# A change to a kernel

A Trainium2 kernel in raw Bass. Each change is traced through the code before it is run; then its result is given, and at the end why.

## The inputs

From the reference program:

~~~python
D_MODEL = 1024
BATCH = 1
SEQ = 256
DEPTH = 2
GRID_W = 64
CTX_LEN = 256
N_HEADS = 8
Q_LORA = 256
KV_LORA = 128
QK_NOPE = 64
QK_ROPE = 32
V_HEAD = 64
ATT_WIDTH = N_HEADS * V_HEAD
ATT_SCALE = (QK_NOPE + QK_ROPE) ** -0.5
ROPE_BASE = 10000.0
Q_BLOCK = 128
FOURIER_WIDTH = 256
POOL_WINDOWS = (2, 4, 8, 16)
POOL_GROUP = 64
POOL_WIDTH = POOL_GROUP * len(POOL_WINDOWS)
N_BRANCH = 3
IN_WIDTH = Q_LORA + KV_LORA + QK_ROPE + FOURIER_WIDTH + POOL_WIDTH + N_BRANCH * D_MODEL
SPLITS = (Q_LORA, Q_LORA + KV_LORA, Q_LORA + KV_LORA + QK_ROPE,
          Q_LORA + KV_LORA + QK_ROPE + FOURIER_WIDTH,
          Q_LORA + KV_LORA + QK_ROPE + FOURIER_WIDTH + POOL_WIDTH)
PEER_HEADS = 8
N_KEYS = 128
N_EXPERTS = N_KEYS * N_KEYS
PEER_QDIM = 256
PEER_TOPK = 16
TOKEN_BLOCK = 128
EPS = 1e-6
DEPTH_2 = 1
HEAD_DIM = 64
ATT_WIDTH_2 = D_MODEL // 2
RWKV_WIDTH = D_MODEL - ATT_WIDTH_2
ATT_HEADS = ATT_WIDTH_2 // HEAD_DIM
RWKV_HEADS = RWKV_WIDTH // HEAD_DIM
AAA_LORA = 64
def setup_inputs(seed=0):
    out = dict(first_inputs(seed))
    for name, value in second_inputs(seed + 1).items():
        if name != "x":
            out[name + "_2"] = value
    return out
def setup_inputs(seed=0):
    import zlib
    import numpy as np
    out = dict(_drawn_inputs(seed))
    spreads = {}
    factors = {'ctx': 3.729,
     'b_mod': 3.685,
     'norm1_g': 5.989,
     'norm2_g': 4.273,
     'b_gate': 8.0,
     'q_norm_g': 8.0,
     'kv_norm_g': 8.0,
     'pool_scale': 7.913,
     'final_g': 2.793,
     'norm1_g_2': 4.937,
     'q_norm_g_2': 8.0,
     'k_norm_g_2': 8.0,
     'w_decay_up_2': 7.856,
     'k_k_2': 5.664,
     'k_a_2': 4.375,
     'lnx_g_2': 8.0,
     'lnx_b_2': 33.274,
     'norm2_g_2': 8.0,
     'peer_w_query_2': 3.573,
     'peer_sub_keys1_2': 3.729,
     'peer_sub_keys2_2': 3.695,
     'peer_u_2': 4.027,
     'peer_v_2': 3.595}
    for name, (base, spread) in spreads.items():
        noise = np.random.default_rng([zlib.crc32(name.encode()), seed]).standard_normal(out[name].shape)
        drawn = base * np.exp(spread * noise) if base else spread * noise
        out[name] = __import__('jax').numpy.asarray(drawn.astype(out[name].dtype))
    for name, factor in factors.items():
        out[name] = (out[name] * factor).astype(out[name].dtype)
    return out
~~~

## The kernel

This version passes the check below. Parts that the changes do not touch are left out, as marked.

~~~python
import math
import numpy as np
import concourse.bass as bass
import concourse.mybir as mybir
from contextlib import ExitStack
F32 = mybir.dt.float32
U32 = mybir.dt.uint32
I32 = mybir.dt.int32
ALU = mybir.AluOpType
ACT = mybir.ActivationFunctionType
AX = mybir.AxisListType.X
M, AD, SU = ALU.mult, ALU.add, ALU.subtract
# ... lines 13 to 18 left out
def const_tables():
# ... lines 20 to 54 left out
    sel = np.zeros((4, 128, 128))
    for q in range(4):
        sel[q, i, 32 * q + s] = 1.0
    c["sel"] = sel.transpose(1, 0, 2)
    c["selT"] = sel.transpose(2, 0, 1)
# ... lines 60 to 63 left out
GROUP2 = ("dist", "lcnt", "tri", "msk", "sel", "selT", "hblk")
WIDTH = {"zeros": 16, "ident": 128, "iota": 16, "cos": 512, "sin": 512, "pool": 2048, "rcos": 32, "rsin": 32,
         "dist": 512, "lcnt": 512, "tri": 512, "msk": 1024, "sel": 512, "selT": 512, "hblk": 8}
# ... lines 67 to 84 left out
class Mem:
    def __init__(self, arena, *ranges):
        self.arena, self.free = arena, [list(r) for r in ranges]
    def __call__(self, *shape, dt=F32):
# ... lines 89 to 97 left out
        if dt is not F32:
# ... lines 99 to 103 left out
class Walk:
    def __init__(self, e, K):
        self.e, self.K, self.S = e, K, K.S
        self.got, self.put, self.known, self.latest, self.before = {}, {}, {}, None, None
# ... lines 108 to 116 left out
    def wait_ge(self, sem, value):
        if value > self.known.get(sem.name, 0):
            self.e.wait_ge(sem, value)
            self.known[sem.name] = value
# ... lines 121 to 123 left out
    def inc(self, sem, n=1):
        self.put[sem.name] = self.put.get(sem.name, 0) + n
        self.before, self.latest = self.latest, (sem, self.put[sem.name])
        return sem, n
# ... lines 128 to 134 left out
        self.K.marks[name] = self.latest
    def bank(self, ring=None):
# ... lines 137 to 140 left out
        return Bank(i, self.uses[i], self.K.psum[:, 512 * i:512 * i + 512])
    def vacant(self, b):
        return self.S.free[b.i], b.n - 1
    def full(self, b):
        return self.S.full[b.i], b.n
    def drained(self, b):
        return self.S.free[b.i], b.n
    def fill(self, b):
        self.before, self.latest = self.latest, (self.S.full[b.i], b.n)
        return self.S.full[b.i], 1
    def drain(self, b):
        self.before, self.latest = self.latest, (self.S.free[b.i], b.n)
# ... lines 153 to 163 left out
    def weave(self, front, back, rate, rings=("front", "back"), slots=(None, None), done=()):
        ring, slot = self.ring, self.slot
        done, owed, hold, steps, left = set(done), 0.0, 0, 0, True
# ... lines 167 to 172 left out
        while True:
# ... lines 174 to 180 left out
            while left and ((need and need not in done) or (owed >= 1.0 and steps >= hold)):
# ... lines 182 to 184 left out
                if said == "end":
                    left = False
# ... lines 187 to 191 left out
            assert not need or need in done or not left, need
        while left:
            left = unit() != "end"
# ... lines 195 to 248 left out
    def qkv(self, l, t, z, m, QT=None, KT=None, VV=None):
        yield from self.units_of(3 * ((QT is not None) + (KT is not None)))
# ... lines 251 to 311 left out
    def steps(self, bf, bt):
# ... lines 313 to 317 left out
    def main(self):
        K, A, NB = self.K, self.K.A, self.K.NB
# ... lines 320 to 458 left out
        self.weave(x_second(), self.modsum(K.H2R, vectors), 0.5, rings=("most", "few"), slots=("two", "third"))
# ... lines 460 to 498 left out
        def preps(bt):
            for d in range(2):
                yield from self.prep(bt % 2, d, chunks_of(bt, d))
# ... lines 502 to 504 left out
        for bt in range(4):
            self.weave(self.steps(bt % 2, bt), preps(bt + 1) if bt < 3 else iter(()), 2.25, rings=("step", "prep"))
# ... lines 507 to 536 left out
def pairs(a):
    return a.rearrange("p g h v -> p (g h v)")
# ... lines 539 to 544 left out
def chunks_of(bt, d):
    return [2 * bt, 2 * bt + 1] if d == 0 else [7 - 2 * bt, 6 - 2 * bt]
class Vector(Walk):
    def tt(self, o, a, b, op, inc=None, free=False):
# ... lines 549 to 551 left out
    def ts(self, o, a, s1, s2, op0, op1, inc=None, free=False):
        if not free:
            self.follow(inc)
        if s2 is None:
# ... lines 556 to 558 left out
    def stt(self, o, a, s, b, op0, op1, inc=None, free=False, accum=None):
# ... lines 560 to 562 left out
    def copy(self, o, a, inc=None):
        self.follow(inc)
        self.e.tensor_copy(o, a).then_inc(*(inc or self.inc(self.S.vec)))
    def red(self, o, a, op, inc=None):
        self.follow(inc)
        self.e.tensor_reduce(o, a, AX, op).then_inc(*(inc or self.inc(self.S.vec)))
    def recip(self, o, a, inc=None):
        self.follow(inc)
        self.e.reciprocal(o, a).then_inc(*(inc or self.inc(self.S.vec)))
    def memset(self, o, v, inc=None):
# ... lines 573 to 578 left out
        K, S = self.K, self.S
# ... lines 580 to 583 left out
        self.tt(K.svb, K.svb, K.cv, M, inc=self.inc(S.silu))
# ... lines 585 to 588 left out
        K, S = self.K, self.S
# ... lines 590 to 601 left out
        K = self.K
# ... lines 603 to 609 left out
        K, S = self.K, self.S
# ... lines 611 to 623 left out
    def modsum(self, at, vectors):
        K, S = self.K, self.S
        bias, md = K.arena[0:1, at:at + 512], K.arena[0:1, at + 512:at + 1024]
        acc = [K.arena[:, at + 1024 + 512 * a:at + 1536 + 512 * a] for a in range(2)]
        made = []
# ... lines 629 to 641 left out
        def finish(n):
            b = made[n]
# ... lines 644 to 650 left out
        for n in range(len(vectors)):
            part(n, 0)
            yield
            if n:
                made.append(self.bank())
# ... lines 656 to 661 left out
        made.append(self.bank())
# ... lines 663 to 670 left out
        S = self.S
# ... lines 672 to 676 left out
        K, S = self.K, self.S
# ... lines 678 to 703 left out
        K = self.K
# ... lines 705 to 714 left out
    def qkv(self, l, t, z, m, QT=None, KT=None, VV=None):
        K, S = self.K, self.S
        n = t % 2
        parts = ([(0, 256)] if QT is not None else []) + ([(256, 128)] if KT is not None else [])
# ... lines 719 to 724 left out
        if QT is not None:
# ... lines 726 to 737 left out
        if KT is not None:
# ... lines 739 to 744 left out
            kr = z[:, 384:416]
            if t < 2:
                self.rope(kr.rearrange("p (h a s e) -> p h a s e", h=1, a=2, s=2), 1, t, m)
# ... lines 748 to 750 left out
            self.copy(kt3[:, :, 64:96], kr.unsqueeze(1).to_broadcast([128, 8, 32]), inc=self.inc(S.k_ready))
# ... lines 752 to 756 left out
        K, S = self.K, self.S
# ... lines 758 to 789 left out
    def spread(self, l, PL, FT, z, cz, pz):
        K = self.K
# ... lines 792 to 803 left out
        for g in range(4):
            r = slice(64 * (g % 2), 64 * (g % 2) + 64)
# ... lines 806 to 859 left out
        S = self.S
# ... lines 861 to 867 left out
    def top16(self, v, ix, src, tmp, b=None):
        e, S, n = self.e, self.S, len(v)
# ... lines 870 to 890 left out
        for j in range(n):
            self.wait_ge(*step[j])
            last = b is not None and j == n - 1
            e.max_index(ix[j][:, 8:16], v[j][:, 8:16], tmp[j]).then_inc(*(self.drain(b) if last else self.inc(S.vec)))
        yield
    def peer_pick(self, l, t, m, ha, hb):
        K, S = self.K, self.S
        SV, SI, SF, CA, TS_, TP, TI, TF, ES = (m[k] for k in ("SV", "SI", "SF", "CA", "TS", "TP", "TI", "TF", "ES"))
        n = hb - ha
        hs, h2 = slice(ha, hb), slice(2 * ha, 2 * hb)
# ... lines 901 to 925 left out
        ks = slice(16 * ha, 16 * hb)
# ... lines 927 to 938 left out
    def gather(self, tiles, tables, gelu, rows):
        K, S = self.K, self.S
        base, total = self.base, NEXT * len(tiles)
        for s in range(total + LAG):
# ... lines 943 to 951 left out
            if s >= GK + 1 and (s - 1) % GK == 0 and s - 1 <= total:
                n_, g = divmod((s - 1) // GK - 1, NEXT // GK)
                ks = slice(GK * g, GK * g + GK)
# ... lines 955 to 984 left out
        K, S = self.K, self.S
# ... lines 986 to 996 left out
        K, S = self.K, self.S
# ... lines 998 to 1011 left out
        K, S = self.K, self.S
        x, h, rs = K.XR[:, t, :], K.H2[:, t, :], K.small[:, t:t + 1]
        self.norm_scale(rs, D)
        self.stt(x, x, rs, K.final_g, M, M, inc=self.inc(S.final_x))
# ... lines 1016 to 1018 left out
        self.tt(h, h, self.sh, AD, inc=self.inc(S.modulated))
# ... lines 1020 to 1032 left out
    def shift(self, j):
        K = self.K
        n, o = (512, 512 * j) if j < 6 else (256, 3072)
        r = slice(o - 1536, o - 1536 + n)
# ... lines 1037 to 1048 left out
        K, S = self.K, self.S
# ... lines 1050 to 1098 left out
        K, S = self.K, self.S
# ... lines 1100 to 1150 left out
    def prep(self, bf, d, chunks):
        K, S = self.K, self.S
# ... lines 1153 to 1163 left out
        self.tt(Q, K.ident.unsqueeze(1).to_broadcast([128, 4, 128]), Mt, SU, inc=self.inc(S.inverse0))
# ... lines 1165 to 1172 left out
        masked(self.bank(), ((3 - d, q["rb"]),))
        self.bank()
        masked(self.bank(), ((3 - d, q["rk"]),))
# ... lines 1176 to 1184 left out
        for ci in range(2):
            b = self.bank()
            self.wait_ge(*self.full(b))
            self.tt(q["ve"][:, 2 * ci:2 * ci + 2, :].rearrange("p g (h v) -> p g h v", h=4), groups(b.ap), K.hb4, M, inc=self.drain(b))
# ... lines 1189 to 1191 left out
        self.tt(Q, Q, units4(b.ap), SU, inc=self.drain(b))
# ... lines 1193 to 1196 left out
        self.memset(self.K.ST, 0.0, inc=self.inc(self.S.state))
        yield
    def steps(self, bf, bt):
        K, S = self.K, self.S
        for ci in range(2):
            for d in range(2):
                b = self.bank()
                self.wait_ge(*self.full(b))
                self.tt(K.UE[d], groups(b.ap), K.hbn4, M, inc=self.drain(b))
                yield
            for d in range(2):
                pr, c = slice(64 * d, 64 * d + 64), chunks_of(bt, d)[ci]
                b2, b3 = self.bank(), self.bank()
                self.wait_ge(*self.full(b2))
                self.tt(K.ST[pr, :], K.ST[pr, :], b2.ap[pr, :], AD, inc=self.drain(b2))
                pc = K.PI[pr, c, :, 31 if d == 0 else 0]
                self.tt(heads(K.ST[pr, :]), heads(K.ST[pr, :]), pc.unsqueeze(2).to_broadcast([64, 8, 64]), M, inc=self.inc(S.state))
                self.wait_ge(*self.full(b3))
                self.tt(K.YE[d], groups(b3.ap), K.hb4, M, inc=self.drain(b3))
                yield
    def close(self):
        K, S = self.K, self.S
        s8, rows = K.small[:, 40:48], K.rows2
        for t in range(2):
            self.wait_ge((S.summed0, S.summed1)[t], 1)
            y = K.psum[:, 512 * (6 + t):512 * (6 + t) + 512]
# ... lines 1223 to 1238 left out
class Tensor(Walk):
    zs, rows_of = {}, {}
    def mm(self, o, l, r, start, stop):
        return self.e.matmul(o, l, r, start=start, stop=stop)
    def turn4(self, b, src, fill=True):
        n = len(src)
        for i, (o, x) in enumerate(src):
            ins = self.e.transpose(o, x, self.K.ident)
            if i == n - 1 and fill:
                ins.then_inc(*self.fill(b))
# ... lines 1249 to 1254 left out
    def modvec(self, l, at, js):
        K = self.K
        m, c0 = (2, 0) if l < 2 else (1, 2)
        for j in js:
# ... lines 1259 to 1265 left out
            i.then_inc(*self.fill(b))
# ... lines 1267 to 1269 left out
    def modsum(self, at, vectors):
        K, S = self.K, self.S
        def total(n):
# ... lines 1273 to 1275 left out
            self.mm(b.ap[0:1, :], K.small[:, 57:58], K.arena[:, at + 1024 + 512 * (n % 2):at + 1536 + 512 * (n % 2)], True, True).then_inc(*self.fill(b))
# ... lines 1277 to 1290 left out
        K, S = self.K, self.S
# ... lines 1292 to 1297 left out
    def modcols(self, at, cols, j):
        K = self.K
# ... lines 1300 to 1305 left out
        ins.then_inc(*self.fill(b))
        yield
    def modulate(self, l, g, i0, who, HT):
        K, S = self.K, self.S
# ... lines 1310 to 1320 left out
    def tok_major(self, l, c0, n, dst, HTs):
# ... lines 1322 to 1324 left out
        for i in range(2 * len(HTs)):
# ... lines 1326 to 1330 left out
            ins.then_inc(*self.fill(b))
# ... lines 1332 to 1342 left out
    def qkv(self, l, t, z, m, QT=None, KT=None, VV=None):
        S, sq, n = self.S, self.sq, t % 2
        parts = ([(0, 2)] if QT is not None else []) + ([(256, 1)] if KT is not None else [])
# ... lines 1346 to 1353 left out
        if QT is not None:
            self.wait_ge(*self.drained(bq))
            for j in range(2):
# ... lines 1357 to 1360 left out
                i.then_inc(*self.fill(bj))
# ... lines 1362 to 1372 left out
        if KT is not None:
            self.wait_ge(*self.drained(b))
            for j in range(2):
                bj = self.bank()
                self.wait_ge(*self.vacant(bj))
                self.mm(bj.ap, m["CK"], sq.ukv[:, 512 * j:512 * j + 512], True, True).then_inc(*self.fill(bj))
# ... lines 1379 to 1386 left out
    def attend(self, nk, bufs, QT, kvs, AT):
        PB, PT, at = bufs
        inner, out = Ring(self.ring.ids[:-1]), Ring(self.ring.ids[-1:])
        def scores(t, h):
# ... lines 1391 to 1394 left out
            ins.then_inc(*self.fill(b))
# ... lines 1396 to 1399 left out
        def values(t, h, bs, ab):
# ... lines 1401 to 1410 left out
            if h == 7:
                ins.then_inc(*self.fill(ab))
# ... lines 1413 to 1427 left out
    def spread(self, l, PL, FT, z, cz, pz):
        K, sq = self.K, self.sq
        turned = []
        for f, km in enumerate((K.kcos, K.ksin)):
            for c in range(2):
# ... lines 1433 to 1436 left out
                i.then_inc(*self.fill(b))
# ... lines 1438 to 1441 left out
        for c in range(2):
# ... lines 1443 to 1449 left out
            i.then_inc(*self.fill(b))
            yield
        pooled = []
        for g in range(4):
# ... lines 1454 to 1457 left out
            i.then_inc(*self.fill(b))
            pooled.append(b)
            yield
        for g in range(4):
            r = slice(64 * (g % 2), 64 * (g % 2) + 64)
# ... lines 1463 to 1465 left out
            self.mm(b.ap[r, 0:256], sq.grp[:, g, :], pz[:, g, :], True, True).then_inc(*self.fill(b))
        self.small_done()
        yield
    def gates(self, l, srcs, MX, gs, ty, HT):
        for j in range(8):
# ... lines 1471 to 1473 left out
            for i in range(3):
# ... lines 1475 to 1479 left out
                ins.then_inc(*self.fill(b))
# ... lines 1481 to 1490 left out
                ins.then_inc(*self.fill(b))
# ... lines 1492 to 1494 left out
    def gate_first(self, l, MX, ga, ty, AT):
# ... lines 1496 to 1498 left out
        for j in range(8):
# ... lines 1500 to 1503 left out
            i.then_inc(*self.fill(b))
# ... lines 1505 to 1507 left out
    def project(self, l, who, MX, ty):
        self.row()
        for c in range(2):
# ... lines 1511 to 1513 left out
            for i in range(2):
# ... lines 1515 to 1518 left out
                ins.then_inc(*self.fill(b))
# ... lines 1520 to 1522 left out
    def peer_q(self, l, t, m, HT, QA):
        S = self.S
        for blk in range(4):
# ... lines 1526 to 1528 left out
            for j in range(4):
# ... lines 1530 to 1533 left out
                i.then_inc(*self.fill(b))
# ... lines 1535 to 1541 left out
    def peer_first(self, l, t, QA, blk):
        K = self.K
# ... lines 1544 to 1550 left out
        ins.then_inc(*self.fill(b))
# ... lines 1552 to 1567 left out
        K, S = self.K, self.S
# ... lines 1569 to 1594 left out
        K, S = self.K, self.S
# ... lines 1596 to 1604 left out
    def z_block(self, t, j):
        K = self.K
# ... lines 1607 to 1617 left out
        ins.then_inc(*self.fill(b))
# ... lines 1619 to 1621 left out
    def shift(self, j):
        K = self.K
        n, o = (512, 512 * j) if j < 6 else (256, 3072)
        self.wait_ge(*self.drained(self.zs[1, j]))
        for t in range(2):
# ... lines 1627 to 1632 left out
            ins.then_inc(*self.fill(bp))
# ... lines 1634 to 1637 left out
            ins.then_inc(*self.fill(bn))
        yield
    def attend2(self):
        K, S = self.K, self.S
# ... lines 1642 to 1651 left out
        def scores(t, h):
            b = self.bank(inner)
            self.wait_ge(*self.vacant(b))
            self.mm(b.ap[:, 0:256], K.QT2[0:64, h, 128 * t:128 * t + 128], K.KT2[0:64, h, :], True, True).then_inc(*self.fill(b))
# ... lines 1656 to 1658 left out
        def values(t, h, ab):
# ... lines 1660 to 1668 left out
            if h == 7:
                ins.then_inc(*self.fill(ab))
# ... lines 1671 to 1680 left out
    def recur(self):
        K, S = self.K, self.S
        for t in range(2):
# ... lines 1684 to 1692 left out
            self.mm(b.ap, K.LTT[:, 2, :], K.LW[:, 4, :], True, True).then_inc(*self.fill(b))
            for d in range(2):
                yield
                for i in (0, 1):
                    b = self.bank()
                    self.wait_ge(*self.vacant(b))
                    self.mm(b.ap, K.LTT[0:64, i, :], K.LW[0:64, 2 * i + d, :], True, True).then_inc(*self.fill(b))
# ... lines 1700 to 1702 left out
            for hf in range(2):
                for i0 in (0, 2):
# ... lines 1705 to 1710 left out
                    ins.then_inc(*self.fill(b))
                    yield
                if hf == 0:
                    self.wait_ge(*self.next(S.keys_made))
                for srcs in ((K.KK, K.KK), K.KKA, K.KD, (r_, r_)):
                    b = self.bank()
                    self.wait_ge(*self.vacant(b))
                    for d in range(2):
                        for i in range(4):
                            h = 4 * hf + i
                            ins = self.mm(b.ap[64 * d:64 * d + 64, 128 * i:128 * i + 128], srcs[d][:, 64 * h:64 * h + 64], K.ident, True, True)
                    ins.then_inc(*self.fill(b))
                    yield
    def prep(self, bf, d, chunks):
        K, S = self.K, self.S
        L, Mt, L2, M2, L4, M4, L8, Q, LO = K.TMP
        q = K.PD[bf][d]
        pr = slice(64 * d, 64 * d + 64)
        units = [(c, g) for c in chunks for g in range(2)]
        def gram(l, r):
            b = self.bank()
            self.wait_ge(*self.vacant(b))
            for n, (c, g) in enumerate(units):
                i = self.mm(b.ap[:, 128 * n:128 * n + 128], part(l, d, c, g), part(r, d, c, g), True, True)
            i.then_inc(*self.fill(b))
            return b
        def prod(l, r, rows=slice(0, 128)):
            b = self.bank()
            self.wait_ge(*self.vacant(b))
            for n in range(4):
                i = self.mm(b.ap[rows, 128 * n:128 * n + 128], l[:, n, :], r[:, n, :], True, True)
            i.then_inc(*self.fill(b))
            return b
        def turned(w):
            b = self.bank()
            self.wait_ge(*self.vacant(b))
            for n, (c, g) in enumerate(units):
                i = self.mm(b.ap[:, 64 * n:64 * n + 64], part(w, d, c, g), K.ident[pr, 64 * d:64 * d + 64], True, True)
            i.then_inc(*self.fill(b))
            return b
        b1, b2 = gram(K.AL, K.BE), gram(K.BE, K.AL)
        yield
        self.wait_ge(*self.drained(b1))
        self.wait_ge(*self.drained(b2))
        b3, b4 = prod(Mt, L), prod(L, Mt)
        yield
        gram(K.AL, K.KA)
        self.wait_ge(*self.drained(b3))
        self.wait_ge(*self.drained(b4))
        b5, b6 = prod(M2, L2), prod(L2, M2)
        yield
        gram(K.BE, K.RO)
        self.wait_ge(*self.drained(b5))
        self.wait_ge(*self.drained(b6))
        b7 = prod(M4, L4)
        bk = gram(K.KA, K.RO)
        yield
        self.wait_ge(*self.next(S.inverse0))
        rows_ = [K.AL, K.BE, K.KA]
        for l, bl in ((L2, None), (L4, None), (L8, b7)):
            if bl:
                self.wait_ge(*self.drained(bl))
            bq = prod(l, Q)
            bt = turned(rows_.pop())
            yield
            self.wait_ge(*self.drained(bq))
        bx = prod(LO, Q)
        by = self.bank()
        self.wait_ge(*self.vacant(by))
        self.turn4(by, [(by.ap[:, 128 * n:128 * n + 128], Q[:, n, :]) for n in range(4)])
        for c in chunks:
            b = self.bank()
            self.wait_ge(*self.vacant(b))
            self.mm(b.ap, K.selT[:, c % 4, :], K.Z2[:, c // 4, 2560:3072], True, True).then_inc(*self.fill(b))
        yield
        self.wait_ge(*self.drained(bx))
        self.wait_ge(*self.drained(by))
        bq = prod(M2, L2)
        self.wait_ge(*self.drained(bq))
        self.wait_ge(*self.drained(bt))
        prod(K.AR, Q, rows=pr)
        self.last_prep = prod(K.LK, Q)
# ... lines 1793 to 1799 stand in the diff
        self.wait_ge(*self.drained(self.last_prep))
        for ci in range(2):
            made = []
            for d in range(2):
                q, pr = K.PD[bf][d], slice(64 * d, 64 * d + 64)
                b = self.bank()
                self.wait_ge(*self.vacant(b))
                self.wait_ge(S.state, max(1, self.states + d))
                for g in range(2):
                    n, cs = 2 * ci + g, slice(256 * g, 256 * g + 256)
                    self.mm(b.ap[:, cs], K.TA[bf][pr, n, :], K.ST[pr, cs], True, False)
# ... lines 1811 to 1843 stand in the diff
            self.wait_ge(*self.next(S.mixed))
            for j in range(2):
                b = self.bank()
                self.wait_ge(*self.vacant(b))
                self.turn4(b, [(b.ap[:, 128 * i:128 * i + 128], K.MIX[:, t, 512 * j + 128 * i:512 * j + 128 * i + 128]) for i in range(4)])
            yield
class Scalar(Walk):
    def act(self, o, i, f, inc=None, scale=1.0, bias=0.0, accum=None, free=False):
        if not free:
            self.follow(inc)
        self.e.activation(o, i, f, bias=bias, scale=scale, accum_out=accum).then_inc(*(inc or self.inc(self.S.act)))
    def evict(self, b, o, i, scale=1.0):
        self.wait_ge(*self.full(b))
        self.act(o, i, ACT.Copy, scale=scale, inc=self.drain(b))
    def fence(self):
        K, S = self.K, self.S
        self.act(K.token_s, K.token_s2, ACT.Copy, inc=self.inc(S.fence_scalar))
        self.wait_ge(*self.next(S.fence_vector))
    def take_row(self, src, stored=False):
        n, buf, there = self.row()
        if n >= 4:
            self.wait_ge(*self.K.marks["row", n - 4])
        if stored:
            for i in range(2):
                self.wait_ge(self.S.mod_out[i], self.put[self.S.mod_out[i].name])
        latest = self.latest
        self.e.dma_start(buf, src.partition_broadcast(128)).then_inc(*self.inc(self.S.row[n % 4], 16))
        self.latest = latest
        return n, buf, there
    def take_mod(self, l, who, i):
        return self.take_row(self.K.modd[2 * l + who, 1024 * i:1024 * i + 1024], True)
    def begin(self):
        K, S = self.K, self.S
        for t in range(2):
            self.e.dma_start(K.XR[:, t, :], K.A["x"][0, 128 * t:128 * t + 128, :]).then_inc(S.x_in, 16)
        for t in range(2):
            self.e.dma_start(K.CR[:, t, :], K.A["ctx"][0, 128 * t:128 * t + 128, :]).then_inc(S.x_in, 16)
        self.e.dma_start(K.cols2, K.A["cols"].rearrange("l p n -> p l n")).then_inc(S.x_in, 16)
        self.wait_ge(*self.next(S.const_in, 32))
        self.act(K.token_s2, K.ident[:, 0:1], ACT.Copy)
        self.act(K.svb, K.cv, ACT.Sigmoid, inc=self.inc(S.silu_sig))
        self.wait_ge(*self.next(S.x_in, 16 * 5))
    def tables(self):
        K, S = self.K, self.S
        self.e.dma_start(K.KC, K.A["k1"]).then_inc(S.tables_in, 16)
        self.e.dma_start(K.KE, K.A["keysT"][0]).then_inc(S.tables_in, 16)
    def tables_there(self):
        self.wait_ge(*self.next(self.S.tables_in, 32))
    def normed(self, t, HT):
        K, S = self.K, self.S
        self.norm_scale(self.X(t), K.small[:, t:t + 1], K.H2[:, t, :])
        for j in range(2):
            b = self.bank()
            self.evict(b, HT[:, 4 * j:4 * j + 4, 128 * (t % 2):128 * (t % 2) + 128], b.ap.rearrange("p (i n) -> p i n", n=128))
            yield
    def modcols(self, at, cols, j):
        self.bank()
        yield
    def modvec(self, l, at, js):
        K, S = self.K, self.S
        m = 2 if l < 2 else 1
        for j in js:
            md = K.arena[0:m, at + 1024 + 512 * (j % 2):at + 1536 + 512 * (j % 2)]
            b = self.bank()
            self.wait_ge(*self.drained(b))
            latest = self.latest
            self.e.dma_start(K.modd[2 * l:2 * l + m, 512 * j:512 * j + 512], md).then_inc(*self.inc(S.mod_out[j % 2], 16))
            self.latest = latest
            yield
    def modsum(self, at, vectors):
        K, S = self.K, self.S
        def store(n, b):
            l, j = vectors[n]
            self.wait_ge(*self.drained(b))
            latest = self.latest
            self.e.dma_start(K.modd[2 * l:2 * l + 1, 512 * j:512 * j + 512], K.arena[0:1, at + 512:at + 1024]).then_inc(*self.inc(S.mod_out[n % 2], 16))
            self.latest = latest
        for n in range(len(vectors)):
            yield
            if n:
# ... lines 1924 to 1936 left out
        S = self.S
        self.act(junk, x, ACT.Square, accum=o, inc=self.inc(S.norm_squares))
        self.wait_ge(*self.next(S.norm_mean))
        self.act(o, o, ACT.Sqrt, inc=self.inc(S.norm_root))
    def modulate(self, l, g, i0, who, HT):
        K, S = self.K, self.S
# ... lines 1943 to 1960 left out
    def qkv(self, l, t, z, m, QT=None, KT=None, VV=None):
        K, n = self.K, t % 2
        parts = ([(0, 256, 24, 2)] if QT is not None else []) + ([(256, 128, 26, 1)] if KT is not None else [])
# ... lines 1964 to 1976 left out
        for dst in (QT, KT):
            if dst is not None:
# ... lines 1979 to 1984 left out
        K, S = self.K, self.S
# ... lines 1986 to 2029 left out
        K = self.K
# ... lines 2031 to 2072 left out
        K, S = self.K, self.S
# ... lines 2074 to 2077 left out
        self.act(gt, gt, ACT.Exp, inc=self.inc(S.gate_exp))
# ... lines 2079 to 2083 left out
    def gather(self, tiles, tables, gelu, rows):
        K, S = self.K, self.S
        base, total = self.base, NEXT * len(tiles)
        for s in range(total + LAG):
            n, k = divmod(s, NEXT)
            yield (tiles[n], k // 32) if s < total and k % 32 == 0 else None
            if s >= GK and s % GK == 0 and s <= total:
                n_, g = divmod(s // GK - 1, NEXT // GK)
                ks = slice(GK * g, GK * g + GK)
# ... lines 2093 to 2115 left out
        K, S = self.K, self.S
# ... lines 2117 to 2123 left out
        K, S = self.K, self.S
# ... lines 2125 to 2146 left out
        K, S = self.K, self.S
# ... lines 2148 to 2180 left out
        K, S = self.K, self.S
# ... lines 2182 to 2221 left out
    def prep(self, bf, d, chunks):
        K = self.K
        L, Mt, L2, M2, L4, M4, L8, Q, LO = K.TMP
        q = K.PD[bf][d]
        pr = slice(64 * d, 64 * d + 64)
# ... lines 2227 to 2243 left out
        for dst in (q["kr"], q["br"], K.AR):
# ... lines 2245 to 2255 left out
        self.evict(b, K.TA[bf][pr, :, :], units4(b.ap[pr, :]))
# ... lines 2257 to 2260 left out
    def steps(self, bf, bt):
        for ci in range(2):
# ... lines 2263 to 2270 left out
        K, S = self.K, self.S
# ... lines 2272 to 2279 left out
class Pool(Walk):
    def modsum(self, at, vectors):
        K, A, S = self.K, self.K.A, self.S
        self.settled()
        for n, (l, j) in enumerate(vectors):
            cs = slice(512 * j, 512 * j + 512)
            rows = (A["w_mod"][l] if l < 2 else A["ada_w_2"][0])[:, cs].rearrange("(p k) n -> p k n", k=8)
# ... lines 2287 to 2295 left out
            self.e.dma_start(K.arena[0:1, at:at + 512], biases[0, cs].partition_broadcast(1)).then_inc(S.sum_bias, 16)
# ... lines 2297 to 2299 left out
        K, S = self.K, self.S
# ... lines 2301 to 2326 left out
class Sync(Walk):
# ... lines 2328 to 2336 left out
        K, S = self.K, self.S
        self.e.dma_start(K.K0, K.A["k0"]).then_inc(S.const_in, 16)
        self.e.dma_start(K.cv, K.A["cvec"].rearrange("p (k n) -> p k n", n=3)).then_inc(S.const_in, 16)
    def modvec(self, l, at, js):
        K, A, S = self.K, self.K.A, self.S
# ... lines 2342 to 2346 left out
        for j in js:
            cs = slice(512 * j, 512 * j + 512)
            if j > 1:
                self.wait_ge(*K.marks["bias", l, j - 2])
            self.e.dma_start(K.arena[0:m, at + 512 * (j % 2):at + 512 * (j % 2) + 512],
                             biases[0, cs].partition_broadcast(m)).then_inc(S.bias_in[j % 2], 16)
            self.fetch(self.load(), lambda a: a.rearrange("p (k n) -> p k n", n=512), src[:, cs].rearrange("(p k) n -> p k n", k=8))
# ... lines 2354 to 2393 left out
        K, A, S = self.K, self.K.A, self.S
# ... lines 2395 to 2400 left out
        K, A, S = self.K, self.K.A, self.S
# ... lines 2402 to 2416 left out
        K, A, S = self.K, self.K.A, self.S
# ... lines 2418 to 2423 left out
        K, S = self.K, self.S
# ... lines 2425 to 2435 left out
def memory(nc, ctx, K):
    K.NB = NB = 53200
    K.arena = arena = ctx.enter_context(nc.sbuf_tensor("arena", [128, NB], F32))
    K.psum = ctx.enter_context(nc.psum_tensor("ps", [128, 4096], F32))
    K.modd = nc.dram_tensor("mod_scratch", (5, 6144), F32, kind="Internal").ap()
    keep = Mem(arena, (0, NB))
    here = lambda: keep.free[0][0]
    K.XR, K.CR = keep(2, D), keep(2, D)
    K.K0 = keep(160)
    K.ident, K.iota = K.K0[:, 16:144], K.K0[:, 144:160]
    K.before, K.after = K.K0[:, 15:143], K.K0[:, 17:145]
    K.small = keep(64)
    K.token_v, K.token_s, K.token_s2 = (K.small[0:1, 60 + i:61 + i] for i in range(3))
    K.token_s2 = K.small[:, 62:63]
    K.token_s = K.small[:, 61:62]
    K.cv, K.svb, K.cols2 = keep(8, 3), keep(8, 3), keep(2, 37)
    K.KE = keep(2048)
# ... lines 2453 to 2455 left out
    K.wbuf = [keep(4096) for _ in range(2)]
    K.BCR = BCR = here()
    K.rowbuf = [keep(D) for _ in range(4)]
    K.H2R = H2R = here()
    K.H2 = keep(4, D)
    K.EI, K.GT = keep(4, 128, dt=I32), keep(4, 128)
    K.GR = GR = here()
    K.BG, K.GR2 = GR + 9728, GR + 4096
    K.wbuf.append(arena[:, GR:GR + 4096])
    gm = Mem(arena, (GR, K.BG))
    K.ds, K.us = [gm(D) for _ in range(ND)], [gm(D) for _ in range(NU)]
    K.dg, K.AA, K.AW = [gm(128) for _ in range(4)], [gm(128) for _ in range(2)], [gm(128) for _ in range(2)]
    K.tpb = gm(512)
    K.HP, K.ap, K.av = K.psum[:, 0:1024], K.psum[:, 1024:1536], K.psum[:, 1536:2048]
    K.routed_at = [(0, 32, 64), (0,), (0, 32, 64), (0,)]
# ... lines 2471 to 2476 left out
    K.KC, c = consts(GROUP1)
    K.kcos, K.ksin = (c[k].rearrange("p (k n) -> p k n", n=256) for k in ("cos", "sin"))
    K.kpool = c["pool"].rearrange("p (g k n) -> p g k n", g=4, k=2)
    K.krc, K.krs = (c[k].rearrange("p (t a e) -> p t a e", t=2, a=2) for k in ("rcos", "rsin"))
    K.K2, c = consts(GROUP2)
    K.dist, K.lcnt = (c[k].rearrange("p (k n) -> p k n", n=256) for k in ("dist", "lcnt"))
    K.tri, K.msk, K.sel, K.selT = (c[k].rearrange("p (k n) -> p k n", n=128) for k in ("tri", "msk", "sel", "selT"))
    K.hb4, K.hbn4 = (c["hblk"][:, i:i + 4].unsqueeze(1).unsqueeze(3).to_broadcast([128, 2, 4, 64]) for i in (0, 4))
    K.HT2 = Mem(arena, (2048, 4096))(8, 256)
    zb, rb = K.BG, K.BG + 6656
    K.Z2 = Mem(arena, (zb, rb))(2, 3328)
    rows = Mem(arena, (rb, NB))
    K.rows2 = {}
    for name, n in (("lnx_g_2", 512), ("lnx_b_2", 512), ("k_k_2", 512), ("k_a_2", 512), ("r_k_2", 512),
                    ("w_decay0_2", 1024), ("a_gate0_2", 1024), ("q_norm_g_2", 64), ("k_norm_g_2", 64)):
        K.rows2[name] = rows(n)
    mb = rows.free[0][0]
    K.MU = rows(2, 1792)
    K.STAY = K.KE[:, 256:2048]
    K.final_g, K.edges = K.H2[:, 2, :], K.H2[:, 3, 0:256]
    K.MIX = K.H2[:, 2:4, :]
    bcm = Mem(arena, (BCR, H2R))
    K.LW, K.QN, K.KN, K.BI = bcm(5, 512), bcm(512), bcm(512), bcm(2, 256)
    wr = [arena[:, WR + 2048 * i:WR + 2048 * i + 2048] for i in range(4)] + [arena[:, GR + 2048 * i:GR + 2048 * i + 2048] for i in range(2)]
    K.AL, K.BE, K.KA, K.RO, K.PI = (w.rearrange("p (c h s) -> p c h s", c=8, h=8) for w in wr[:5])
    K.GG, K.BON = (w.rearrange("p (t n) -> p t n", n=512) for w in (wr[5][:, 0:1024], wr[5][:, 1024:2048]))
# ... lines 2503 to 2511 left out
    early = Mem(arena, (BCR, BCR + 2560), (rb + 1024, rb + 4608), (ab + 3072, K.BG), (mb, NB))
    late = Mem(arena, (2048, 4096), (BCR + 2560, H2R), (zb, zb + 2560), (zb + 3328, zb + 3328 + 2560), (ab, ab + 3072))
    def batch(mem):
        return [dict(rb=mem(4, 128), rk=mem(4, 128), tl=mem(4, 128), br=mem(4, 64), kr=mem(4, 64), ve=mem(4, 256)) for _ in range(2)]
# ... lines 2516 to 2520 left out
    K.UE, K.YE = [late(2, 4, 64) for _ in range(2)], [late(2, 4, 64) for _ in range(2)]
    K.S1, K.S2 = late(512), late(512)
def semaphores(nc, ctx):
# ... lines 2524 to 2545 left out
    S.summed0, S.summed1, S.var_mean, S.var_root, S.mixed = one("summed0"), one("summed1"), one("var_mean"), one("var_root"), one("mixed")
# ... lines 2547 to 2608 left out
~~~

## The check

Each version is built for the chip and then run in the instruction-level simulator with its race detector on. The run must end, and the outputs must be finite and agree with the reference within bounds. A version can fail by a data race, a semaphore race, a deadlock, NaN or inf, wrong values, a read of memory that it has not written, or a refusal by the build. The simulator fills memory that was never written with NaN and refuses most reads of bytes that still belong to an earlier tile.

## Change 1, to the kernel above

~~~diff
--- before.py
+++ after.py
@@ -1793,7 +1793,7 @@
         yield
     def first_state(self):
         self.wait_ge(*self.next(self.S.state))
-        self.left, self.states = {0: 8, 1: 8}, 0
+        self.left, self.states, self.placing = {0: 8, 1: 8}, 0, None
         yield
     def steps(self, bf, bt):
         K, S = self.K, self.S
@@ -1811,33 +1811,45 @@
                     i = self.mm(b.ap[:, cs], q["tl"][:, n, :], q["ve"][:, n, :], False, True)
                 i.then_inc(*self.fill(b))
                 made.append(b)
+                self.place()
                 yield
             for d in range(2):
                 q, pr, c = K.PD[bf][d], slice(64 * d, 64 * d + 64), chunks_of(bt, d)[ci]
                 b2, b3 = self.bank(), self.bank()
+                ug = [K.UE[d][:, g, :, :].rearrange("p h v -> p (h v)") for g in range(2)]
+                self.wait_ge(*self.vacant(b2))
+                for g in range(2):
+                    n, cs = 2 * ci + g, slice(256 * g, 256 * g + 256)
+                    self.mm(b2.ap[pr, cs], q["kr"][:, n, :], q["ve"][:, n, :], True, False)
+                    if g == 0:
+                        self.wait_ge(*self.drained(made[d]))
+                    i = self.mm(b2.ap[pr, cs], q["br"][:, n, :], ug[g], False, True)
+                i.then_inc(*self.fill(b2))
                 self.wait_ge(*self.vacant(b3))
-                self.wait_ge(*self.drained(made[d]))
-                ug = [K.UE[d][:, g, :, :].rearrange("p h v -> p (h v)") for g in range(2)]
                 for g in range(2):
                     n, cs = 2 * ci + g, slice(256 * g, 256 * g + 256)
                     self.mm(b3.ap[:, cs], part(K.RO, d, c, g), K.ST[pr, cs], True, False)
                     self.mm(b3.ap[:, cs], q["rb"][:, n, :], ug[g], False, False)
                     i = self.mm(b3.ap[:, cs], q["rk"][:, n, :], q["ve"][:, n, :], False, True)
                 i.then_inc(*self.fill(b3))
-                self.wait_ge(*self.vacant(b2))
-                for g in range(2):
-                    n, cs = 2 * ci + g, slice(256 * g, 256 * g + 256)
-                    self.mm(b2.ap[pr, cs], q["br"][:, n, :], ug[g], True, False)
-                    i = self.mm(b2.ap[pr, cs], q["kr"][:, n, :], q["ve"][:, n, :], False, True)
-                i.then_inc(*self.fill(b2))
-                self.wait_ge(*self.drained(b3))
-                ti = c // 4
-                self.left[ti] -= 1
-                i = self.mm(K.psum[:, 512 * (6 + ti):512 * (6 + ti) + 512], K.sel[:, c % 4, :], pairs(K.YE[d]), self.left[ti] == 7, self.left[ti] == 0)
-                if self.left[ti] == 0:
-                    i.then_inc(*self.inc(S.summed0 if ti == 0 else S.summed1))
+                self.place()
+                self.placing = b3, c, d
                 yield
             self.states += 2
+        if bt == 3:
+            self.place()
+    def place(self):
+        K, S = self.K, self.S
+        if self.placing is None:
+            return
+        b3, c, d = self.placing
+        self.placing = None
+        self.wait_ge(*self.drained(b3))
+        ti = c // 4
+        self.left[ti] -= 1
+        i = self.mm(K.psum[:, 512 * (6 + ti):512 * (6 + ti) + 512], K.sel[:, c % 4, :], pairs(K.YE[d]), self.left[ti] == 7, self.left[ti] == 0)
+        if self.left[ti] == 0:
+            i.then_inc(*self.inc(S.summed0 if ti == 0 else S.summed1))
     def close(self):
         K, S = self.K, self.S
         for t in range(2):
~~~

### Trace

1. The diff, in order.
 - `first_state` gains `self.placing = None`.
 - In the first `d` loop of `Tensor.steps`, `self.place()` follows the `fill` of the bank that feeds `UE[d]`.
 - In the second `d` loop the product into `b2` (`kr`, `br`, `ve`, `ug`) moves ahead of the product into `b3` (`RO`, `ST`, `rb`, `rk`). Inside `b2`, `kr` now goes first with `start=True`, `br` goes second, and the wait on `drained(made[d])` sits between them at `g == 0`.
 - The sum into PSUM bank 6 or 7 moves into `place()`, delayed by one slot, with a last call when `bt == 3`.
 - The Vector side of `steps` is unchanged.

2. `placing`, first trips. Is it read before it is set? `first_state` sets None and the first `place()` returns on None. At ci=0, d=0 of the second loop, `place()` again sees None, then stores (b3, c, 0). At d=1 it places d=0, then stores d=1. At ci=1, the first loop's d=0 call places d=1, and the d=1 call finds None. The last trip (bt=3, ci=1, d=1) leaves one pending, and `if bt == 3: self.place()` flushes it. That gives 16 placements in all, 4 per `bt`, and 8 per `ti`, matching `{0: 8, 1: 8}`. The `start` flag (`left == 7`) and `stop` flag (`left == 0`) still fall on the first and last placement of each `ti`, since the order is unchanged. This closes.

3. `K.YE[d]` under the delayed read. Can Vector overwrite `YE[0]` before the placement has read it? Vector writes it after `self.wait_ge(*self.full(b3))` of the next ci. The placement of d=0 at ci is issued in d=1's slot of the same ci, ahead of the next `b3` matmuls for d=0. The tensor-engine page of the Trainium skill says that matmuls start and complete in program order, so the later `full(b3)` implies the placement has finished. For d=1, the placement is issued just after the next ci's first `UE` product, still before that ci's `b3` for d=1. `drained(b3)` orders the read after Vector's write. This closes for both directions.

4. Could the new waits cycle? `place()` waits for `drained(b3)` of the previous slot. Vector reaches that drain after `full(b2)` and `full(b3)` of that slot, both issued earlier on the tensor queue. Vector's preceding drains of the `made` banks also need only earlier fills. In the reordered body, `drained(made[d])` follows a `fill` done in the first loop. The order in which banks are taken, `b2, b3 = self.bank(), self.bank()`, is the same on both engines. The printed lines show no cycle. The ring sizes lie in left-out lines.

5. `b2` accumulation. For g=0, `kr` starts and `br` adds into columns 0:256; for g=1 the same happens in columns 256:512. The second `start` clears bits over the whole bank and the written quadrants, but by then the g=0 group has had its last matmul, so nothing of it is added to again. The wait in the middle of an open group changes no bits, since no other matmul is issued to that bank. The operands are those of the old code in another order. `q["br"]` and `q["kr"]` are covered by the wait on `last_prep`. `ug` is first read by `br`, behind the wait on `drained(made[d])`, and `b3`'s `rb` product comes later on the same queue. This closes.

6. `K.UE[d]` overwritten too early? Vector's next write of `UE[d]` waits for `full(b)` of the next ci's product, issued behind both `br` and `rb` of this ci. PE order closes it.

7. `K.ST[pr, cs]`, read by `self.mm(b3.ap[:, cs], part(K.RO, d, c, g), K.ST[pr, cs], True, False)`. Who writes it, and behind what? Vector does:
 `self.wait_ge(*self.full(b2))`
 `self.tt(K.ST[pr, :], K.ST[pr, :], b2.ap[pr, :], AD, inc=self.drain(b2))`
 then a multiply in place that increments `S.state`, and only then `self.wait_ge(*self.full(b3))`.
 In the old order the tensor queue held the `b3` matmuls, with their reads of `ST`, and then the `b2` matmuls whose last one increments `full(b2)`. PE order made `full(b2)` imply that the `ST` reads were over.

8. The new order at bt=0, ci=0, d=0: `kr`, wait on `drained(made[0])`, `br`, `kr`, `br` with `i.then_inc(*self.fill(b2))`, then the wait on `vacant(b3)`, then `RO x ST[0:64, 0:256]`, `rb`, `rk`, `RO x ST[0:64, 256:512]`. Once the fourth `b2` matmul completes, Vector may write `ST[0:64, :]` while the two `RO` matmuls are still queued or streaming.

9. Does any other wait order them? On the tensor side, before the `RO` matmul there is only `vacant(b3)`, which asks for the drain of the bank's previous use, and then the matmul itself. On Vector, `tt` takes `free=False`; the visible `ts` shows that this means `self.follow(inc)`, and the printed `Walk` fields tie such a follow to Vector's own latest increment. `inc=self.drain(b2)` is an increment, not a wait. The wait on `S.state` with `max(1, self.states + d)` stands in front of the next ci's `TA` product and comes too late. `full(b3)` comes after both writes of `ST`. So neither direction is ordered: the read needs the old state, and the write has no wait covering that read.

10. A middle and the last trip: at ci=1, d=1, the same pair meets on `ST[64:128, :]`, again with `full(b2)` issued before the `RO` reads. It recurs in all 16 slots, the last included, where Vector still updates `ST`. The Trainium skill's overview page says that engines run in parallel and synchronize only through semaphores, so nothing implicit closes it.

11. Weighing. The delayed placement, the buffers `UE` and `YE`, the accumulation flags and the flush all close. The swap of `b2` and `b3` removes the only ordering between the tensor reads of `K.ST` and Vector's in-place update. A race on `ST` is therefore expected in the very first slot, on any schedule where the detector checks ordering. Wrong output from a state updated too early would be the same fault seen later. The forecast is a data race in SBUF.

Verdict before the run: it fails with a data race (chance of passing: 3 in 100).

### Result

The version failed with a data race.

~~~text
RaceCondition: Single-core race (core 0)
WRITE(arena) without proper synchronization with prior op READ(arena) which is PE instruction #4317, but this WRITE is only synchronized with PE instructions through #4316.
Prior Instruction I-15992 :  PE Matmult out=[dt.float32@ps_set+512:[[4096, 128], [1, 256]]] in=[dt.float32@arena_set+41570:[[53200, 64], [1, 256]], dt.float32@arena_set+16738:[[53200, 64], [1, 128]]] start_tensor_calc=True stop_tensor_calc=False tile_size=(64, 128) tile_position=(0, 0) 
Current Instruction I-7164 : DVE TensorTensor wait:S[free3]>=54 out=[dt.float32@arena_set+41570:[[53200, 64], [1, 512]]] in=[dt.float32@arena_set+41570:[[53200, 64], [1, 512]], dt.float32@ps_set:[[4096, 64], [1, 512]]] op=AluOpType.add  update:S[free0]++1
~~~

## Trying a fix

Steps 7 to 9 found this fault. Read #4317 is `b3`'s first `RO` product at bank offset 512, over `ST` at 41570; #4316 is `b2`'s last matmul. The write on 64 partitions is Vector's `d == 0` add, which drains `b2`. Both `RO` reads must precede `fill(b2)`.

~~~diff
--- before.py
+++ after.py
@@ -1819,15 +1819,14 @@
                 ug = [K.UE[d][:, g, :, :].rearrange("p h v -> p (h v)") for g in range(2)]
                 self.wait_ge(*self.vacant(b2))
+                self.wait_ge(*self.vacant(b3))
                 for g in range(2):
                     n, cs = 2 * ci + g, slice(256 * g, 256 * g + 256)
+                    self.mm(b3.ap[:, cs], part(K.RO, d, c, g), K.ST[pr, cs], True, False)
                     self.mm(b2.ap[pr, cs], q["kr"][:, n, :], q["ve"][:, n, :], True, False)
                     if g == 0:
                         self.wait_ge(*self.drained(made[d]))
                     i = self.mm(b2.ap[pr, cs], q["br"][:, n, :], ug[g], False, True)
-                i.then_inc(*self.fill(b2))
-                self.wait_ge(*self.vacant(b3))
-                for g in range(2):
-                    n, cs = 2 * ci + g, slice(256 * g, 256 * g + 256)
-                    self.mm(b3.ap[:, cs], part(K.RO, d, c, g), K.ST[pr, cs], True, False)
+                    if g == 1:
+                        i.then_inc(*self.fill(b2))
                     self.mm(b3.ap[:, cs], q["rb"][:, n, :], ug[g], False, False)
                     i = self.mm(b3.ap[:, cs], q["rk"][:, n, :], q["ve"][:, n, :], False, True)
~~~

Both `RO` reads now precede the `br` that raises `full(b2)`, so Vector's `ST` writes are ordered behind them, while `b2` still fills before `b3`'s last two products. Each bank finishes its g=0 group before g=1 starts, so no `start` cuts an open sum. Fill counts and bank order stay. `vacant(b3)` is waited for earlier, as in the old code, and should add no cycle. The remaining risk is a hidden fault in the delayed placement, which looks small. Chance of passing: 94 in 100.

The patched version passed the check.

The run confirms that the race is gone and that the delayed placement passes with it; the patched version was not run on a chip. The patch cures the fault. "Both `RO` reads must precede `fill(b2)`" holds for this repair alone: a wait for `full(b3)` ahead of Vector's `ST` writes would also order them. Given up is part of `b2`'s lead: four of `b3`'s six products now precede `fill(b2)`.

## Why change 1 failed

An increment on a matmul covers that matmul and those issued before it, and none issued after it: by the Trainium skill's tensor-engine page, matmuls complete in program order. Before the change, the whole `b3` loop stood ahead of `fill(b2)`, which protected `ST`.

Only semaphores order the two engines, as step 10 says, so on a chip too the `RO` products could read an updated state; whether they do depends on timing, which no run here measured.

The trace in hindsight. The forecast was right. Steps 7 and 8 decided it.

Step 9 is true only of the stretch after `fill(b2)` in "before the `RO` matmul there is only `vacant(b3)`": the same slot also has `vacant(b2)` and `drained(made[d])` ahead of it on the tensor queue. Neither makes Vector wait for the read, so the finding stands. Step 9 also guessed at `follow`, whose lines are left out; the printed wait `S[free3]>=54` fits it.

The totals of step 2 hold: 4 × 2 × 2 = 16 placements, 8 per `ti`. Its "4 per `bt`" counts the slots; because of the delay the placements issued in the four trips are 3, 4, 4 and 5. Step 4 rested on unseen ring sizes; the patched version keeps `place()` and passed, which settles that delay for the simulator.

To carry over. When instructions on one queue are reordered, check what each completion increment used to imply about earlier reads and writes, and whether another engine touches those bytes behind waits that no longer cover them.
